# A change to a kernel

A Trainium2 kernel in Tile. Each change is traced through the code before it is run; then its result is given, and at the end why.

## The inputs

From the reference program:

~~~python
D_MODEL = 1024
BATCH = 1
SEQ = 512
DEPTH = 1
CHUNK = 64
N_MEM = 256
EPS = 1e-6
NEG_INF = -1e30
N_NORMS = 6
BRANCH_DIM = D_MODEL // 2
N_BRANCH = 3
HEAD_DIM = 64
A_Q_HEADS = BRANCH_DIM // HEAD_DIM
A_KV_HEADS = 2
A_GROUP = A_Q_HEADS // A_KV_HEADS
A_Q_DIM = A_Q_HEADS * HEAD_DIM
A_KV_DIM = A_KV_HEADS * HEAD_DIM
WINDOW = 128
WINDOW_CHUNKS = WINDOW // CHUNK
ATT_BLOCK = 128
SGU_CHUNK = 128
SGU_GROUPS = 4
SGU_DIM = BRANCH_DIM
SGU_GROUP_DIM = SGU_DIM // SGU_GROUPS
POOL_WINDOWS = (2, 4, 8, 16)
POOL_GROUPS = 4
POOL_DIM = BRANCH_DIM
POOL_GROUP_DIM = POOL_DIM // POOL_GROUPS
IN_SIZES = (A_Q_DIM, A_KV_DIM, A_KV_DIM, SGU_DIM, SGU_DIM, POOL_DIM, N_BRANCH * D_MODEL)
IN_DIM = A_Q_DIM + 2 * A_KV_DIM + 2 * SGU_DIM + POOL_DIM + N_BRANCH * D_MODEL
MEM_HEADS = 4
MEM_HEAD_DIM = 128
MEM_DIM = MEM_HEADS * MEM_HEAD_DIM
D_FF = 4 * D_MODEL
MLA_HEADS = 8
MLA_Q_RANK = 384
MLA_KV_RANK = 256
MLA_NOPE_DIM = 64
MLA_ROPE_DIM = 32
MLA_V_DIM = 64
FOX_HEADS = 8
def setup_inputs(seed=0):
    out = dict(first_inputs(seed))
    for name, value in second_inputs(seed + 1).items():
        if name != "x":
            out[name + "_2"] = value
    return out
def setup_inputs(seed=0):
    import zlib
    import numpy as np
    out = dict(_drawn_inputs(seed))
    spreads = {}
    factors = {'attn_sinks': 8.0,
     'b_ada_2': 8.0,
     'norm1_g_2': 8.0,
     'mla_qa_g_2': 8.0,
     'mla_kva_g_2': 8.0,
     'w_uq_2': 4.902,
     'mla_q_g_2': 8.0,
     'mla_k_g_2': 8.0,
     'fox_q_g_2': 8.0,
     'fox_k_g_2': 8.0,
     'b_f_2': 4.184,
     'norm2_g_2': 8.0}
    for name, (base, spread) in spreads.items():
        noise = np.random.default_rng([zlib.crc32(name.encode()), seed]).standard_normal(out[name].shape)
        drawn = base * np.exp(spread * noise) if base else spread * noise
        out[name] = __import__('jax').numpy.asarray(drawn.astype(out[name].dtype))
    for name, factor in factors.items():
        out[name] = (out[name] * factor).astype(out[name].dtype)
    return out
~~~

## The kernel

This version passes the check below. Parts that the changes do not touch are left out, as marked.

~~~python
import math
from contextlib import ExitStack
import numpy as np
import concourse.bass as bass
import concourse.tile as tile
from concourse import mybir
from concourse._compat import with_exitstack
import concourse._compat as _compat
def _warn_once_fixed(msg, *args, **kwargs):
    kwargs.pop("level", None)
    pass
_compat.warn_once_per_call_stack = _warn_once_fixed
_compat.log.warn_once_per_call_stack = _warn_once_fixed
try:
    import concourse.bass as _b
    _b.log.warn_once_per_call_stack = _warn_once_fixed
except Exception:
    pass
FT = mybir.dt.float32
FR = mybir.dt.float32r
BF = mybir.dt.bfloat16
F16 = mybir.dt.float16
I32 = mybir.dt.int32
U32 = mybir.dt.uint32
AF = mybir.ActivationFunctionType
OP = mybir.AluOpType
AX = mybir.AxisListType
PSUM = bass.MemoryType.PSUM
DRAM = bass.MemoryType.DRAM
S = 512
D = 1024
KT = 8
EPS = 1e-6
NEG = -1e30
P_LAYOUT = [
# ... lines 36 to 44 left out
P_N = _n
C_LAYOUT = [
# ... lines 47 to 54 left out
C_N = _n
# ... lines 56 to 58 left out
    def put(name, a):
        a = np.asarray(a, f)
        c[:, C_COL[name]:C_COL[name] + a.shape[1]] = a
# ... lines 62 to 80 left out
def pack_fm(w, tiles):
    k = w.shape[0] // 128
    cols = np.concatenate(tiles)
    a = w[:, cols].reshape(k, 128, len(tiles), 128)
    return np.ascontiguousarray(a.transpose(2, 1, 0, 3))
def rng_tiles(lo, hi):
    return [np.arange(i, i + 128) for i in range(lo, hi, 128)]
def col(v):
    return np.asarray(v).reshape(-1, 128).T
def lay_out(i):
    f = np.float32
    a = {}
    fm = lambda t: np.ascontiguousarray(t.reshape(t.shape[0], KT, 128).transpose(2, 1, 0))
    a["xT"] = fm(i["x"][0])
    a["memT"] = fm(i["mem"][0])
    w = i["w_in"][0]
    tiles = [np.concatenate([np.arange(j * 64, j * 64 + 64), np.arange((4 + j) * 64, (4 + j) * 64 + 64)]) for j in range(4)]
# ... lines 98 to 144 left out
    def put(name, b):
        b = np.asarray(b)
        b = b.reshape(128, -1)
        p[:, P_COL[name]:P_COL[name] + b.shape[1]] = b
# ... lines 149 to 161 left out
    gq, gk = i["mla_q_g_2"], i["mla_k_g_2"]
    z = lambda n: np.zeros(n, f)
    o = lambda n: np.ones(n, f)
    sw = lambda g: np.concatenate([g[80:96], g[64:80]])
    put("qa_e", np.concatenate([gq[:64], gq[64:], z(32)]))
    put("qb_e", np.concatenate([z(96), sw(gq)]))
# ... lines 168 to 177 left out
def tile_kernel(ctx, tc, I, out):
    nc = tc.nc
    V, A, G, T = nc.vector, nc.scalar, nc.gpsimd, nc.tensor
    per = ctx.enter_context(tc.tile_pool(name="per", bufs=1))
    dram = ctx.enter_context(tc.tile_pool(name="dram", bufs=1, space=DRAM))
    class Pools:
        pass
    pl = Pools()
    def open_psum(**bufs):
        st = ExitStack()
        pl.psum = st.enter_context(tc.tile_pool(name="psum", bufs=1, space=PSUM, reuse_waits="tile"))
        pl.banks = bufs
        return st
    def ps(name, tag, shape=(128, 512)):
        return pl.psum.tile(list(shape), FT, name=name, tag=tag, bufs=pl.banks[tag])
    x = per.tile([128, KT, S], FT, name="x")
    prm = per.tile([128, P_N], FT, name="prm")
    cst = per.tile([128, C_N], FT, name="cst")
    nc.sync.dma_start(x[:, 0], I["xT"][:, 0])
    nc.sync.dma_start(prm, I["params"])
    def P(name, j=0, n=1):
        return prm[:, P_COL[name] + j:P_COL[name] + j + n]
    def C(name, j=0, n=1):
        return cst[:, C_COL[name] + j:C_COL[name] + j + n]
    ident = C("ident", 0, 128)
    one = C("one")
    def g(name, dt=FT, shape=(128, 512)):
        return pl.g.tile(list(shape), dt, name=name, tag="g")
    def small(name, n, dt=FT):
        if n <= 8:
            return pl.sm.tile([128, n], dt, name=name, tag="s", bufs=40)
        return pl.sm.tile([128, n], dt, name=name, tag="sb", bufs=6)
    def split(h, l, src, scale=None, eng=None):
        if scale is None:
            A.activation(h, src, AF.Copy)
            (eng or V).tensor_tensor(l, src, h.bitcast(FT), op=OP.subtract)
        else:
            A.activation(h, src, AF.Copy, scale=scale)
            V.scalar_tensor_tensor(l, src, scale, h.bitcast(FT), op0=OP.mult, op1=OP.subtract)
    fillers = []
    pl.fill = .34
    count = [0]
    def fetch(ap, n=1024, eng=None, later_=None):
        r = pl.w.tile([128, 1024], FT, name="wr", tag="wr", bufs=pl.nr)
        nc.sync.dma_start(r[:, :n], ap)
        h = pl.w.tile([128, 1024], FR, name="wh", tag="wh", bufs=pl.nh)
        l = pl.w.tile([128, 1024], FR, name="wl", tag="wl", bufs=pl.nh)
        if later_ is None:
            split(h[:, :n], l[:, :n], r[:, :n], eng=eng)
        else:
            A.activation(h[:, :n], r[:, :n], AF.Copy)
            later_.append(lambda: V.tensor_tensor(l[:, :n], r[:, :n], h[:, :n].bitcast(FT), op=OP.subtract))
        count[0] += pl.fill
        if fillers and count[0] > .999:
            count[0] -= 1
            fillers.pop(0)()
        return h[:, :n], l[:, :n]
    events, clock = [], [0]
    def tick():
        clock[0] += 1
        while events and events[0][0] <= clock[0]:
            events.pop(0)[1]()
    def at_times(times, steps):
        events.extend([(clock[0] + after, f) for after, f in zip(times, steps)])
        events.sort(key=lambda e: e[0])
    def settle(done=None, c=None):
        while events and (done is None or c.start not in done):
            events.pop(0)[1]()
    def mm3(o, pairs, first=True, last=True):
        n = len(pairs)
        for j, ((wh, wl), (xh, xl)) in enumerate(pairs):
            T.matmul(o, wh, xh, start=first and j == 0, stop=False)
            T.matmul(o, wh, xl, start=False, stop=False)
            T.matmul(o, wl, xh, start=False, stop=last and j == n - 1)
            tick()
    def linear(w, X, tag="mm"):
        h, l = w if isinstance(w, tuple) else fetch(w, len(X) * 128)
        h = h.rearrange("p (k c) -> p k c", c=128)
        l = l.rearrange("p (k c) -> p k c", c=128)
        o = ps("acc", tag)
        mm3(o, [((h[:, j], l[:, j]), X[j]) for j in range(len(X))])
        return o
    def linear2(w, X):
        k = len(X)
        h, l = w if isinstance(w, tuple) else fetch(w, 2 * k * 128)
        h = h.rearrange("p (m k c) -> p m k c", m=2, k=k)
        l = l.rearrange("p (m k c) -> p m k c", m=2, k=k)
        for a in range(2):
            o = ps("acc", "mm")
            mm3(o, [((h[:, a, j], l[:, a, j]), X[j]) for j in range(k)])
            yield o
    def ss_cols(o, sq, rhs):
        for t in range(sq.shape[-1] // 128):
            T.matmul(o[:, t], sq[:, t * 128:(t + 1) * 128], rhs, start=True, stop=True)
    def rsqrt_mean(dst, src, n, inv):
        v = small("vv", n)
        V.tensor_scalar(v, src, inv, EPS, op0=OP.mult, op1=OP.add)
        G.tensor_tensor(dst, v, mhalf[:, :n], op=OP.pow)
    def turned(o, src, rows=0):
        T.transpose(o, src, ident[rows:, rows:])
    def ss_turned(dst, o, sq, w):
        for t in range(sq.shape[-1] // 128):
            turned(o[:, t * 128:(t + 1) * 128], sq[:, t * 128:(t + 1) * 128])
        V.tensor_reduce(dst, o[:, :sq.shape[-1]].rearrange("p (c n) -> p c n", n=w), axis=AX.X, op=OP.add)
    def bcast(r, name, tag="tp", nt=4):
        o = ps(name, tag)
        for t in range(nt):
            turned(o[:, t * 128:(t + 1) * 128], r[:, t:t + 1].to_broadcast([128, 128]))
        return o
    def token_rstd(sq, dim, nt=4, name="rs", tag="tp"):
        o = ps(name + "_p", tag)
        r = small(name, nt)
        if nt == 4:
            v = small("rs_", nt)
            ss_turned(v, o, sq, 128)
        else:
            v = o[:, :nt]
            ov = o[:, :nt].rearrange("p (t c) -> p t c", c=1)
            ss_cols(ov, sq, one)
        rsqrt_mean(r, v, nt, 1.0 / dim)
        return r
    class SumSq:
        def __init__(self, width=512, tag="sq"):
            self.acc, self.width, self.tag = None, width, tag
        def add(self, src):
            if self.width == 256:
                q = pl.bd.tile([128, 256], FT, name="sq", tag=self.tag, bufs=3)
            else:
                q = g("sq")
            A.activation(q, src, AF.Square)
            if self.acc is None:
                self.acc = q
            else:
                G.tensor_tensor(self.acc, self.acc, q, op=OP.add)
    st1 = ExitStack()
    pl.sm = st1.enter_context(tc.tile_pool(name="small", bufs=1))
    pl.w = st1.enter_context(tc.tile_pool(name="weights", bufs=1))
    pl.nr, pl.nh = 3, 4
    stg1 = ExitStack()
    pl.bd = stg1.enter_context(tc.tile_pool(name="boundary", bufs=1))
    pl.g = stg1.enter_context(tc.tile_pool(name="generic", bufs=32))
    sta = ExitStack()
    adp = sta.enter_context(tc.tile_pool(name="ada", bufs=1))
    st_ps = open_psum(mm=4, sc=2, tp=2)
    ada = {}
    def ada_unit(c, k):
        def run():
            r = pl.w.tile([128, 1024], FT, name="wr", tag="wr", bufs=pl.nr)
            nc.sync.dma_start(r, I["w_ada"][k * 128:(k + 1) * 128, c * 1024:(c + 1) * 1024])
            if k == 0:
                ada[c] = adp.tile([128, 1024], FT, name="adaacc", tag="adaacc", bufs=1)
# ... lines 329 to 337 left out
    ALL = slice(0, 512)
    pl.tag2 = "tp"
    HALVES = (slice(0, 256), slice(256, 512))
    def run(rests):
        f = rests.pop(0)
        if f:
            f()
    class Gained:
        def __init__(self, j0):
            self.j0, self.X, self.R, self.ss, self.done = j0, [], None, {}, set()
        def take(self, k, c=ALL):
# ... lines 349 to 351 left out
            gain = P("g_norm", self.j0 + k)
            A.activation(h[:, c], x[:, k, c], AF.Copy, scale=gain)
            if k == 0:
                self.ss[c.start] = SumSq(c.stop - c.start, "sq2")
# ... lines 356 to 358 left out
            def rest():
                V.scalar_tensor_tensor(l[:, c], x[:, k, c], gain, h[:, c].bitcast(FT), op0=OP.mult, op1=OP.subtract)
            return rest
        def sums(self, c=ALL):
            self.r = token_rstd(self.ss[c.start].acc, D, nt=(c.stop - c.start) // 128, name="nr", tag=pl.tag2)
        def finish(self, c=ALL):
            n = (c.stop - c.start) // 128
            rp = bcast(self.r, "nrb", nt=n, tag=pl.tag2)
            if self.R is None:
                self.R = g("R")
            V.tensor_copy(self.R[:, c], rp[:, :n * 128])
            return self.R
    class Collect:
        def __init__(self, j0, c=ALL):
            self.j0, self.c, self.n = j0, c, c.stop - c.start
            self.ys, self.ss = {}, SumSq(self.n)
        def take(self, m, o, keep):
            self.ss.add(o)
            A.activation(keep, o, AF.Copy, scale=P("g_norm", self.j0 + m))
            self.ys[m] = keep
        def sums(self):
            self.r = token_rstd(self.ss.acc, D, nt=self.n // 128, name="pr")
        def finish(self, then):
            rp = bcast(self.r, "prb", nt=self.n // 128)[:, :self.n]
            rests = []
            for k in range(KT):
                t = g("pt_")[:, :self.n]
                V.tensor_tensor(t, self.ys[k], rp, op=OP.mult)
                V.tensor_tensor(x[:, k, self.c], x[:, k, self.c], t, op=OP.add)
                rests.append(then(k, self.c))
                if len(rests) > (self.n == 256):
                    run(rests)
            while rests:
                run(rests)
    def there_and_back(w, first=()):
        held = list(first)
        for m in range(KT):
            if m >= len(held):
                held.append(fetch(w[m]))
            yield HALVES[0], m, held[m]
        for m in range(KT - 1, -1, -1):
            yield HALVES[1], m, held[m] if m >= KT - 4 else fetch(w[m])
    def part(X, c):
        return [(h[:, c], l[:, c]) for h, l in X]
    def norms(times, y, n, c):
        def start(f, *a):
            return lambda: f(*a)
        steps = [start(n.sums, c), start(n.finish, c)]
        if y is not None:
            steps = [y.sums, start(y.finish, n.take)] + steps
        at_times(times, steps)
    def linears_halved(ws_, n):
        os_ = [ps("acc", "mm" if i < 4 else "sc") for i in range(len(ws_))]
        for c in HALVES:
            settle(n.done, c)
            for w, o in zip(ws_, os_):
                parts = [[p.rearrange("p (k c) -> p k c", c=128) for p in hl]
                         for hl in ([w] if isinstance(w, tuple) else w)]
                nk = KT // len(parts)
                mm3(o[:, c], [((parts[j // nk][0][:, j % nk], parts[j // nk][1][:, j % nk]), p)
                              for j, p in enumerate(part(n.X, c))])
        return os_
# ... lines 421 to 427 left out
    n0 = Gained(0)
    for k in range(KT):
        n0.take(k)()
    X = n0.X
    identr = per.tile([128, 128], FR, name="identr")
    V.tensor_copy(identr, ident)
    identb = per.tile([128, 128], BF, name="identb")
    V.tensor_copy(identb, ident)
    maskw = per.tile([128, 256], BF, name="maskw")
    G.memset(maskw, 0.0)
    G.memset(maskw[0:64, 192:256], NEG)
    G.memset(maskw[64:128, 0:64], NEG)
    maskc = per.tile([128, 128], BF, name="maskc")
    io = per.tile([128, 128], FT, name="io")
    G.iota(io, pattern=[[1, 128]], base=0, channel_multiplier=-1, allow_small_or_imprecise_dtypes=True)
    V.tensor_scalar(maskc, io, 0.0, NEG, op0=OP.is_gt, op1=OP.mult)
    mhalf = per.tile([128, 64], FT, name="mhalf")
    G.memset(mhalf, -0.5)
    mod = per.tile([128, 48], FT, name="mod")
    silc = per.tile([128, 8], FT, name="silc")
    first_p = [linear(w, X) for w in w_first[:1]]
    n0.sums()
    R = n0.finish()
    first_p += [linear(w, X) for w in w_first[1:]]
    st2 = ExitStack()
    br = st2.enter_context(tc.tile_pool(name="branches", bufs=1))
    def proj_in(m):
        return linear(I["w_in"][m], X)
    def branch_tiles():
        h = br.tile([128, 4, 512], FR, name="bh", tag="bh", bufs=2)
        l = br.tile([128, 4, 512], FR, name="bl", tag="bl", bufs=2)
        return h, l
# ... lines 460 to 467 left out
    def gelu_in(o):
        z = g("suz")
        V.tensor_tensor(z, o, R, op=OP.mult)
        A.activation(z, z, AF.Gelu_apprx_tanh)
        return z
# ... lines 473 to 481 left out
        A.activation(z, o, AF.Square, accum_out=ss)
        r = small("rsv", 1)
        rsqrt_mean(r, ss, 1, 1.0 / 512)
        V.scalar_tensor_tensor(z, o, r, gs, op0=OP.mult, op1=OP.mult)
        vn.append(z)
    yh, yl = branch[1] = branch_tiles()
    for c in range(4):
# ... lines 489 to 492 left out
        V.tensor_tensor(z.rearrange("p (n i) -> p n i", n=4), o.rearrange("p (n i) -> p n i", n=4),
                        bs[:, c:c + 1].to_broadcast([128, 4, 128]), op=OP.add)
        V.tensor_tensor(z, z, u[c], op=OP.mult)
        split(yh[:, c], yl[:, c], z)
    A.activation(silc, P("c", 0, 8), AF.Tanh, scale=0.5)
    V.scalar_tensor_tensor(silc, silc, 1.0, P("c", 0, 8), op0=OP.add, op1=OP.mult)
    V.tensor_scalar(silc, silc, 0.5, None, op0=OP.mult)
# ... lines 500 to 503 left out
    for m in range(5):
        o = proj_in(m)
        d = g("qk")
        V.tensor_tensor(d, o, R, op=OP.mult)
        q.append(d)
    kk = q.pop()
    o = proj_in(5)
    vf = g("vf")
    V.tensor_tensor(vf, o, R, op=OP.mult)
# ... lines 513 to 515 left out
    vt = g("vt")
    A.activation(vt, vt_p, AF.Copy)
    yh, yl = branch[0] = branch_tiles()
    soft = {}
    def win_scores(n, kv):
# ... lines 521 to 523 left out
        for pr in range(2):
            s = ps("s", "sc").rearrange("p (a k) -> p a k", a=2)
            for a in range(2):
                j = 2 * pr + a
                T.matmul(s[:, a, c0:], q[j][rows, n * 128:(n + 1) * 128],
                         kk[rows, (n - 1) * 128 + c0:(n + 1) * 128], start=True, stop=False)
                T.matmul(s[:, a, c0:], identb, maskw[:, c0:], start=False, stop=True)
            sk = P("sinks", 4 * kv + 2 * pr, 2)
            mx = small("mx", 2)
# ... lines 533 to 550 left out
    def win_values(n):
        kbs = [1] if n == 0 else [0, 1]
        pts = {}
        for kv in range(2):
            for kb in kbs:
# ... lines 556 to 561 left out
                else:
                    A.activation(pts[kv, kb], pp, AF.Copy)
        o = ps("o", "tp")
        for kb in kbs:
# ... lines 566 to 576 left out
    NG = 8
# ... lines 578 to 580 left out
    def gate(j):
        if j >= len(order):
            return
        n, m = order[j]
        o = proj_in(18 + n * 8 + m)
        t = br.tile([128, 512], FT, name="gate", tag="gate", bufs=NG)
        V.tensor_tensor(t, o, R, op=OP.mult)
        A.activation(t, t, AF.Tanh, scale=0.5)
        gate_of[n, m] = t
# ... lines 590 to 609 left out
    for gi, w in enumerate((2, 4, 8, 16)):
        o = proj_in(14 + gi)
        c = br.tile([128, 528], FT, name="pc", tag="pc", bufs=2)
# ... lines 613 to 616 left out
        while step < w:
            lo += step
            b = br.tile([128, 528], FT, name="pb", tag="pb", bufs=2)
# ... lines 620 to 622 left out
        d = g("pd")
        V.scalar_tensor_tensor(d, a[:, 16:], 1.0 / w, c[:, 16:], op0=OP.mult, op1=OP.subtract)
        f = small("pf", 16)
        V.tensor_tensor(f, a[:, 16:32], C("poolinv", gi * 16, 16), op=OP.mult)
# ... lines 627 to 632 left out
    M = []
# ... lines 634 to 649 left out
    mp_ = st2.enter_context(tc.tile_pool(name="mem", bufs=1, reuse_waits="tile"))
    mem = mp_.tile([128, KT, 256], FT, name="mem")
    nc.sync.dma_start(mem, I["memT"])
    MX = []
    mh = mp_.tile([128, KT, 256], FR, name="mh_")
    ml = mp_.tile([128, KT, 256], FR, name="ml_")
# ... lines 656 to 660 left out
    Rm = mp_.tile([128, 256], FT, name="Rm")
    rms = []
    def mem_norm():
        rms.append(token_rstd(mss.acc, D, nt=2, name="nmr"))
        rm_p = bcast(rms[0], "nmb", nt=2)
        V.tensor_copy(Rm, rm_p[:, :256])
    mk = mp_.tile([128, 4, 256], FT, name="mk")
    mv = mp_.tile([128, 2, 512], FT, name="mv")
    n2 = Gained(16)
    at_times((3, 5, 10, 50, 55), [mem_norm, y1.sums, lambda: y1.finish(n2.take), n2.sums, n2.finish])
    pl.fill = 0
# ... lines 672 to 694 left out
    X = n2.X
    sc_m = 1.0 / math.sqrt(128)
    OM = []
    qms, pms = {}, {}
    def mem_query(hd):
        o = linear(I["w_q_mem"][hd], X)
        qms[hd] = g("qm")
        settle()
        V.tensor_tensor(qms[hd], o, n2.R, op=OP.mult)
    def mem_scores(hd):
        p = pms[hd] = mp_.tile([128, 4, 256], FT, name="pm", tag="pm", bufs=2)
# ... lines 706 to 751 left out
    pl.tag2 = "sc"
# ... lines 753 to 770 left out
    X, R = n4.X, n4.R
    st2.close()
    pl.fill = 0
    st3 = ExitStack()
    tab = st3.enter_context(tc.tile_pool(name="tables", bufs=1, reuse_waits="tile", side="right"))
    st2 = ExitStack()
    ff = st2.enter_context(tc.tile_pool(name="ffn", bufs=1, reuse_waits="tile"))
    yacc = ff.tile([128, KT, 512], FT, name="yacc")
    MAGIC = 12582912.0
# ... lines 780 to 782 left out
        V.tensor_scalar(ang, posf, invf, None, op0=OP.mult)
        kq = g("kq")
        V.tensor_scalar(kq, ang, 1.0 / (2.0 * math.pi), MAGIC, op0=OP.mult, op1=OP.add)
        V.tensor_scalar(kq, kq, MAGIC, None, op0=OP.subtract)
# ... lines 787 to 794 left out
        A.activation(cs, ang, AF.Sin, scale=0.5)
# ... lines 796 to 798 left out
    def table(sn, cs, a, b, sgn, more, name):
        bc = small("bc", 1)
        V.tensor_tensor(bc, b, sgn, op=OP.mult)
        ac = a
        if more is not None:
            ac = small("ac", 1)
            V.tensor_tensor(ac, a, more, op=OP.mult)
        t = tab.tile([128, 512], FT, name=name, tag=name)
        V.tensor_scalar(t, cs, ac, None, op0=OP.mult)
        V.scalar_tensor_tensor(t, sn, bc, t, op0=OP.mult, op1=OP.add)
        tabs[name] = t
    def rotary_tables():
        posi = g("posi", I32)
        nc.sync.dma_start(posi, bass.AP(tensor=I["pos"].tensor, offset=I["pos"].offset, ap=[[0, 128], [1, 512]]))
        posf = g("posf")
        V.tensor_copy(posf, posi)
        sn, cs = trig(posf, C("invf_e"))
        table(sn, cs, P("qa_e"), P("qb_e"), C("sgn_e"), P("ka_e"), "tq_e")
        sn, cs = trig(posf, C("invf_o"))
        table(sn, cs, P("qa_o"), P("qb_o"), C("sgn_o"), P("ka_o"), "tq_o")
        table(sn, cs, P("kpa"), P("kpb"), C("sgn_o"), None, "tk")
    pl.fill = 1
    for gr in range(4):
        U = []
        for m in range(8):
# ... lines 824 to 828 left out
            h = ff.tile([128, 512], FR, name="uh", tag="uh", bufs=10)
            l = ff.tile([128, 512], FR, name="ul", tag="ul", bufs=10)
# ... lines 831 to 845 left out
    class Modulated:
        def __init__(self, gname, sh, scl):
            self.g1 = small("g1", 8)
            self.sh = sh
            V.scalar_tensor_tensor(self.g1, mod[:, scl * 8:scl * 8 + 8], 1.0, P(gname, 0, 8), op0=OP.add, op1=OP.mult)
            self.X, self.ss, self.done = [], {}, set()
        def take(self, k, c=ALL):
            if c.start not in self.ss:
                self.ss[c.start] = SumSq(c.stop - c.start, "sq2")
            self.ss[c.start].add(x[:, k, c])
        def sums(self, c=ALL):
            self.r = token_rstd(self.ss[c.start].acc, D, nt=(c.stop - c.start) // 128, name="mr", tag=pl.tag2)
        def finish(self, c=ALL):
# ... lines 859 to 861 left out
            for k in range(KT):
                if len(self.X) == k:
                    self.X.append(pl.X())
                t = pl.bd.tile([128, 256], FT, name="mt", tag="mt", bufs=3)
# ... lines 866 to 876 left out
    def fetch_u(ap):
        r = pl.w.tile([128, 1024], FT, name="wr", tag="wr", bufs=pl.nr)
        nc.sync.dma_start(r, ap)
        parts = []
        for c in (slice(0, 512), slice(512, 1024)):
            h, l = (ff.tile([128, 512], FR, name=n, tag=n, bufs=10) for n in ("uh", "ul"))
            split(h, l, r[:, c])
            parts.append((h, l))
        return parts
    pl.X = lambda: (g("xh", FR), g("xl", FR))
# ... lines 887 to 903 left out
    X = m1.X
# ... lines 905 to 907 left out
    at = st2.enter_context(tc.tile_pool(name="attn", bufs=1, reuse_waits="tile"))
    x1 = dram.tile([128, KT, S], FT, name="x1")
    nc.sync.dma_start(x1, x)
    fq, fk = [x[:, m] for m in range(4)], [x[:, 4 + m] for m in range(4)]
    rf = at.tile([128, 64], FT, name="rf", tag="rf")
    vfox = at.tile([128, 4, 512], FT, name="vfox")
    sums = []
    def fox_sums():
        m, s = sums.pop(0)
        fp_ = ps("fss", "tp")
        v = small("fss_", 8)
        ss_turned(v, fp_, s, 64)
        rsqrt_mean(rf[:, m * 8:m * 8 + 8], v, 8, 1.0 / 64)
# ... lines 921 to 937 left out
    class LowRank:
        def __init__(self, gname, dim, name):
            self.gname, self.dim, self.name, self.parts, self.ss = gname, dim, name, [], SumSq()
        def take(self, o):
            h, l = g(self.name + "h", FR), g(self.name + "l", FR)
            split(h, l, o, P(self.gname, len(self.parts)))
            self.ss.add(o)
            self.parts.append((h, l))
        def finish(self):
            r = at.tile([128, 4], FT, name=self.name + "r", tag=self.name + "r")
            o = ps("lr_p", "tp")
            v = small("lr_", 4)
            ss_turned(v, o, self.ss.acc, 128)
            rsqrt_mean(r, v, 4, 1.0 / self.dim)
            return r
# ... lines 953 to 957 left out
    CKV, CQ = ckv.parts, cq.parts
# ... lines 959 to 963 left out
    A.activation(sq, o, AF.Square, scale=C("kpe"))
# ... lines 965 to 976 left out
    krot = at.tile([128, 512], FT, name="krot")
# ... lines 978 to 982 left out
    for m in range(4):
        o = ps("acc", "mm")
        mm3(o, [((h[:, m, k], l[:, m, k]), CKV[k]) for k in range(2)])
        zz = at.tile([128, 512], FT, name="kn", tag="kn", bufs=4)
        V.tensor_tensor(zz, o, Rckv, op=OP.mult)
# ... lines 988 to 994 left out
    vmla = at.tile([128, 4, 512], FT, name="vmla")
# ... lines 996 to 1004 left out
    rk = at.tile([128, 32], FT, name="rk", tag="rk")
    rsqrt_mean(rk, ks, 32, 1.0 / 96)
    fc = at.tile([8, 512], FT, name="fc", tag="fc")
    nfc = at.tile([8, 512], FT, name="nfc", tag="nfc")
# ... lines 1009 to 1019 left out
        A.activation(e, e, AF.Exp, scale=-1.0)
        V.tensor_scalar(d, e, 2.0, None, op0=OP.add)
        V.reciprocal(d, d)
        V.tensor_tensor(e, e, d, op=OP.mult)
        V.tensor_tensor(d, e, e, op=OP.mult)
# ... lines 1025 to 1027 left out
        V.scalar_tensor_tensor(pz, pz, 1.0, e, op0=OP.add, op1=OP.mult)
        V.tensor_scalar(z, z, 0.0, None, op0=OP.min)
        V.scalar_tensor_tensor(z, pz, -2.0, z, op0=OP.mult, op1=OP.add)
        return z, tri
    def forget_sums(z, tri):
        cp = ps("fc_p", "tp")
        for t in range(4):
            T.matmul(cp[:8, t * 128:], z[:, t * 8:(t + 1) * 8], tri[:, :512 - t * 128],
                     start=t == 0, stop=t == 3, skip_group_check=True)
        A.activation(fc, cp[:8], AF.Copy)
        A.activation(nfc, cp[:8], AF.Copy, scale=-1.0)
# ... lines 1039 to 1042 left out
    SEG = [0, 128, 384, 768]
    PSEG = [0, 512, 896, 1152]
    ATT = {}
    def start_head(i):
        p = at.tile([128, 1280], FT, name="ap", tag="ap", bufs=AP)
        if i % 2 == 0:
            sums_[i // 2] = small("asm", 8).rearrange("p (t a) -> p t a", a=2)
        ATT[i] = (p, small("anm", 4), sums_[i // 2])
# ... lines 1051 to 1064 left out
    def turn_keys(i, n_):
        p = ATT[i][0]
        if i not in PT:
            PT[i] = at.tile([128, 1280], FT, name="apt", tag="apt", bufs=2)
# ... lines 1069 to 1080 left out
    def scale_out(j):
        r = sums_.pop(j)
        V.reciprocal(r, r)
        RS[j] = at.tile([128, 512], FT, name="ox", tag="ox", bufs=1)
        A.activation(RS[j].rearrange("p (t a c) -> p t a c", t=4, a=2),
                     r[:, :, :, None].to_broadcast([128, 4, 2, 64]), AF.Copy)
    def values(j):
# ... lines 1088 to 1092 left out
        rb = at.tile([128, 512], FT, name="ob", tag="ob", bufs=2)
# ... lines 1094 to 1101 left out
        def rest():
            V.tensor_tensor(rb, o, rb, op=OP.mult)
            O[j] = g("oh", FR), g("ol", FR)
            split(*O[j], rb)
# ... lines 1106 to 1108 left out
    AP = 3
# ... lines 1110 to 1112 left out
    RX = {}
    def fox_scale(i):
        j = (i - 8) // 2
        for k, c0 in enumerate((j * 8, 32 + j * 8)):
            RX[i, k] = g("rx")
            A.activation(RX[i, k].rearrange("p (t c) -> p t c", c=64),
                         rf[:, c0:c0 + 8, None].to_broadcast([128, 8, 64]), AF.Copy)
    def fox_norm(zt, rx, parts_):
        o = ps("fb_p", "tp")
        for t in range(4):
            turned(o[:, t * 128:(t + 1) * 128], rx[:, t * 128:(t + 1) * 128])
        for y, r, gain in parts_:
            if gain is None:
                V.tensor_tensor(y[r], zt[r], o[r], op=OP.mult)
            else:
                V.scalar_tensor_tensor(y[r], zt[r], gain[r], o[r], op0=OP.mult, op1=OP.mult)
    def queries_load(j):
        h, l = fetch(I["w_uq"][j], 768)
        wuq[j] = (h.rearrange("p (m k c) -> p m k c", m=2, k=3), l.rearrange("p (m k c) -> p m k c", m=2, k=3))
# ... lines 1132 to 1156 left out
        A.activation(s, qp, AF.Square, scale=C("real_o" if a else "real_e"))
# ... lines 1158 to 1169 left out
        V.tensor_tensor(v, v, rcq, op=OP.mult)
        V.tensor_tensor(v, v, rcq, op=OP.mult)
        rq = small("rq", 4)
        rsqrt_mean(rq, v, 4, 1.0 / 96)
        def rest():
            kh = g("kh")
            lo, hi = slice(0, 64), slice(64, 128)
            nr, rr = (hi, lo) if a else (lo, hi)
            V.tensor_tensor(kh[nr], kn[j][nr], kb_p[nr], op=OP.mult)
            V.tensor_tensor(kh[rr], krot[rr], kb_p[rr], op=OP.mult)
            V.scalar_tensor_tensor(rq, rq, 96.0 ** -0.5, rcq, op0=OP.mult, op1=OP.mult)
            Q[i] = (qh, kh, rq)
# ... lines 1182 to 1196 left out
    O = {}
# ... lines 1198 to 1247 left out
    values(7)
    later.pop()()
    st_ps.close()
    st_ps = open_psum(mm=5, tp=3)
    O = [O[j] for j in range(8)]
# ... lines 1253 to 1255 left out
    hx = hs.enter_context(tc.tile_pool(name="h2", bufs=1, reuse_waits="tile", side="right"))
    pl.X = lambda: (hx.tile([128, 512], FR, name="hh", tag="hh", bufs=8),
                    hx.tile([128, 512], FR, name="hl", tag="hl", bufs=8))
    pl.tag2 = "tp"
# ... lines 1260 to 1273 left out
    X = m2.X
    stg1.close()
    st_ps.close()
    NT, ND = 128, 384
    DENSE = slice(NT, 512)
    stg1 = ExitStack()
    pl.g = stg1.enter_context(tc.tile_pool(name="generic2", bufs=4, reuse_waits="tile"))
    sp = stg1.enter_context(tc.tile_pool(name="sparse", bufs=1, reuse_waits="tile"))
    st_ps = open_psum(mm=3, sc=3, tp=2)
    XD = part(X, DENSE)
    SP0, SPN, BUD, ST, CUT = 12, 40, 3.05, 3, 69
    THREE = range(2, 32, 3)
    AHEAD = [e for e in range(4, 128) if e % 4 < 2 or (e % 4 == 2 and e // 4 in THREE)]
    ROWS = {False: (1, 1, 1, 1, 1, 1, 1, 0), True: (1, 1, 0, 1, 1, 1, 0, 1)}
    FIRST = AHEAD + [0, 1, 2, 3, 6]
    NB = len(AHEAD)
    xd = dram.tile([128, 4, D], FT, name="xd")
    Gd = dram.tile([32, 128, 12, 4, 32], FT, name="Gd")
    stash = dram.tile([NB, 128, ND], FT, name="stash")
    def up(w, dst):
        h, l = w
        h = h.rearrange("p (k c) -> p k c", c=128)
        l = l.rearrange("p (k c) -> p k c", c=128)
        o = ps("acc", "mm")[:, :ND]
        mm3(o, [((h[:, j], l[:, j]), XD[j]) for j in range(KT)])
        A.activation(dst, o, AF.Gelu_apprx_tanh)
    def ua():
        return pl.g.tile([128, ND], FT, name="ua", tag="ua")
    st2 = ExitStack()
    rt = st2.enter_context(tc.tile_pool(name="route", bufs=1, reuse_waits="tile"))
    st4 = ExitStack()
    rs = st4.enter_context(tc.tile_pool(name="scores", bufs=1, reuse_waits="tile", side="right"))
    iota = C("iota", 0, 128)
    iota2 = rt.tile([128, 128, 2], F16, name="iota2")
    V.tensor_copy(iota2, iota[:, :, None].to_broadcast([128, 128, 2]))
    iotar = rt.tile([128, 16, 16], BF, name="iotar")
    V.tensor_copy(iotar, iota[:, :16, None].to_broadcast([128, 16, 16]))
    BIGN = -3.0e38
    v16s = [rt.tile([128, 16, 16], FT, name="v16", tag="v16", bufs=4) for _ in range(4)]
    i16s = [rt.tile([128, 16, 16], U32, name="i16", tag="i16", bufs=4) for _ in range(4)]
    for b in range(4):
        QP = []
        for m in range(b * 4, b * 4 + 4):
            o = first_p[m] if m < 3 else linear(I["w_pq"][m], X)
            z = rs.tile([128, 512], FT, name="qp", tag="qp", bufs=8)
            A.activation(z, o, AF.Copy)
            QP.append(z)
        skT = rs.tile([128, 4, 128], FT, name="skT", tag="skT", bufs=2)
        nc.sync.dma_start(skT, I["skT"][:, b * 4:b * 4 + 4])
        for tt in range(4):
            v16, i16 = v16s[tt], i16s[tt]
            o = ps("scp", "sc")
            sc = rs.tile([128, 4, 128], FT, name="scr", tag="scr", bufs=2)
            for a in range(4):
                T.matmul(o[:, a * 128:(a + 1) * 128], QP[a][:, tt * 128:(tt + 1) * 128], skT[:, a], start=True, stop=True)
            A.activation(sc.rearrange("p a n -> p (a n)"), o, AF.Copy)
            for a in range(4):
                hp = b * 4 + a
# ... lines 1332 to 1337 left out
    for tt in range(4):
        for q4 in range(2):
# ... lines 1340 to 1342 left out
            z = pl.g.tile([128, 512], FT, name="ua", tag="ua")
            A.activation(z, o, AF.Copy)
            nc.sync.dma_start(xd[:, tt, q4 * 512:(q4 + 1) * 512], z)
    g2d = dram.tile([128, D], FT, name="g2d")
    for q4 in range(2):
        o = ps("g2_p", "tp")
        for j in range(4):
            c = 40 + q4 * 4 + j
            turned(o[:, j * 128:(j + 1) * 128], mod[:, c:c + 1].to_broadcast([128, 128]))
        z = pl.g.tile([128, 512], FT, name="ua", tag="ua")
        A.activation(z, o, AF.Copy)
        nc.sync.dma_start(g2d[:, q4 * 512:(q4 + 1) * 512], z)
    htok = sp.tile([128, 1024], FT, name="htok")
    for q4 in range(2):
        o = ps("ht_p", "tp")
        for j in range(4):
            h, l = X[q4 * 4 + j]
            oj = o[:, j * 128:(j + 1) * 128]
            T.matmul(oj, h[:, :NT], identr, start=True, stop=False)
            T.matmul(oj, l[:, :NT], identr, start=False, stop=True)
        A.activation(htok[:, q4 * 512:(q4 + 1) * 512], o, AF.Copy)
    urow, vrow = (sp.tile([128, 128], I32, name=n) for n in ("urow", "vrow"))
    sgate, sdot = (sp.tile([128, 128], FT, name=n) for n in ("sgate", "sdot"))
    ysp = sp.tile([128, 1024], FT, name="ysp")
    v_rows = I["peer_v"].rearrange("a b d -> (a b) d")
    def row_of(table, rows, k):
        r = sp.tile([128, 1024], FT, name="row", tag="row", bufs=NROW)
        G.indirect_dma_start(out=r, out_offset=None, in_=table,
                             in_offset=bass.IndirectOffsetOnAxis(ap=rows[:, k:k + 1], axis=0))
        return r
    def sparse_dot(k, r):
        V.scalar_tensor_tensor(r, r, 1.0, htok, op0=OP.mult, op1=OP.mult, accum_out=sdot[:, k:k + 1])
        if k % 16 == 15:
            c = sdot[:, k - 15:k + 1]
            A.activation(c, c, AF.Gelu_apprx_tanh)
    def sparse_weight(h):
        c = slice(h * 16, h * 16 + 16)
        V.tensor_tensor(sgate[:, c], sgate[:, c], sdot[:, c], op=OP.mult)
    def sparse_add(k, r):
        if k == 0:
            V.tensor_scalar(ysp, r, sgate[:, 0:1], None, op0=OP.mult)
        else:
            V.scalar_tensor_tensor(ysp, r, sgate[:, k:k + 1], ysp, op0=OP.mult, op1=OP.add)
    NROW, LAG = 4, 3
    todo, due = [], []
    for k in range(144):
        if k < 128:
            todo.append((False, k))
        if k >= 16:
            todo.append((True, k - 16))
    def sparse(n=1):
        for _ in range(n):
            if todo:
                v, k = todo.pop(0)
                due.append((v, k, row_of(v_rows if v else I["peer_u_rows"], vrow if v else urow, k)))
            if due and (len(due) > LAG or not todo):
                v, k, r = due.pop(0)
                if v:
                    if k % 16 == 0:
                        sparse_weight(k // 16)
                    sparse_add(k, r)
                else:
                    sparse_dot(k, r)
    st4 = ExitStack()
    rg = st4.enter_context(tc.tile_pool(name="gates", bufs=1, reuse_waits="tile", side="right"))
    after_up = []
    ETs, GGs, stgs = {}, {}, {}
    def small3(name, dt=FT):
        return rt.tile([128, 128], dt, name=name, tag=name, bufs=1)
    def route(tt):
        v16, i16 = v16s[tt], i16s[tt]
        ib = rt.tile([128, 16, 16], BF, name="ib", tag="ib", bufs=1)
        V.tensor_copy(ib, i16)
        vp = v16.rearrange("p (h s) k -> p h s k", s=2)
        s1, s2 = vp[:, :, 0], vp[:, :, 1]
        cand = rt.tile([128, 8, 80], FT, name="cand", tag="cand", bufs=1)
        V.tensor_tensor(cand[:, :, 0:16], s1[:, :, 0:1].to_broadcast([128, 8, 16]), s2, op=OP.add)
        V.tensor_tensor(cand[:, :, 16:72].rearrange("p h (i j) -> p h i j", j=8),
                        s1[:, :, 1:8, None].to_broadcast([128, 8, 7, 8]),
                        s2[:, :, None, 0:8].to_broadcast([128, 8, 7, 8]), op=OP.add)
        V.tensor_tensor(cand[:, :, 72:80], s1[:, :, 8:16], s2[:, :, 0:1].to_broadcast([128, 8, 8]), op=OP.add)
        yield 1.1
        ts_ = rt.tile([128, 8, 16], FT, name="ts_", tag="ts_", bufs=1)
        pi = rt.tile([128, 8, 16], U32, name="pi", tag="pi", bufs=1)
        for h0 in range(0, 8, 2):
# ... lines 1428 to 1432 left out
            for h in two:
                V.match_replace(cand[:, h], ts_[:, h, 0:8], cand[:, h], BIGN)
            for h in two:
                V.max(ts_[:, h, 8:16], cand[:, h])
            for h in two:
                V.max_index(pi[:, h, 8:16], ts_[:, h, 8:16], cand[:, h])
            yield 1.5
        ex = sgate if tt == 0 else small3("ex")
        exv = ex.rearrange("p (h k) -> p h k", k=16)
        V.tensor_tensor(exv, ts_, ts_[:, :, 0:1].to_broadcast([128, 8, 16]), op=OP.subtract)
        A.activation(ex, ex, AF.Exp)
        pf, fl, w8, jj, ii = (small3(n) for n in ("pf", "fl", "w8", "jj", "ii"))
        V.tensor_copy(pf, pi.rearrange("p h k -> p (h k)"))
        V.tensor_scalar(fl, pf, 0.125, 1.4375, op0=OP.mult, op1=OP.subtract)
        V.tensor_scalar(fl, fl, MAGIC, MAGIC, op0=OP.add, op1=OP.subtract)
        V.tensor_scalar(w8, pf, 72.0, 0.0, op0=OP.subtract, op1=OP.max)
        V.scalar_tensor_tensor(ii, fl, 0.0, w8, op0=OP.max, op1=OP.add)
        V.scalar_tensor_tensor(jj, fl, -8.0, pf, op0=OP.mult, op1=OP.add)
        V.scalar_tensor_tensor(jj, jj, 8.0, w8, op0=OP.subtract, op1=OP.subtract)
        V.tensor_scalar(fl, pf, 8.0, 8.0, op0=OP.is_ge, op1=OP.mult)
        V.tensor_tensor(jj, jj, fl, op=OP.add)
        V.tensor_scalar(fl, pf, 16.0, 8.0, op0=OP.is_ge, op1=OP.mult)
        V.tensor_tensor(jj, jj, fl, op=OP.subtract)
        yield 2.0
        iv = ib.rearrange("p (h s) k -> p h s k", s=2)
        E = []
        for side, rank in ((0, ii), (1, jj)):
            rb = small3("rb", BF)
            V.tensor_copy(rb, rank)
            e = small3("e%d" % side)
            oh = rt.tile([128, 8, 16, 16], BF, name="oh", tag="oh", bufs=1)
            V.tensor_tensor(oh, rb.rearrange("p (h k) -> p h k", k=16)[:, :, None, :].to_broadcast([128, 8, 16, 16]),
                            iotar[:, None].to_broadcast([128, 8, 16, 16]), op=OP.is_equal)
            yield 1.3
            V.tensor_tensor(oh, oh, iv[:, :, side, :, None].to_broadcast([128, 8, 16, 16]), op=OP.mult)
            yield 2.2
            for n in (8, 4, 2):
                V.tensor_tensor(oh[:, :, :n], oh[:, :, :n], oh[:, :, n:2 * n], op=OP.add)
            V.tensor_tensor(e.rearrange("p (h k) -> p h k", k=16), oh[:, :, 0], oh[:, :, 1], op=OP.add)
            E.append(e)
            yield 1.3
        sm = small("gsm", 8)
        V.reduce_sum(sm, exv, axis=AX.X)
        V.reciprocal(sm, sm)
        V.tensor_tensor(exv, exv, sm[:, :, None].to_broadcast([128, 8, 16]), op=OP.mult)
        if tt == 0:
            V.scalar_tensor_tensor(pf, E[0], 128.0, E[1], op0=OP.mult, op1=OP.add)
            V.tensor_copy(urow, pf)
            V.scalar_tensor_tensor(fl, E[1], 128.0, E[0], op0=OP.mult, op1=OP.add)
            V.tensor_copy(vrow, fl)
            yield 1.2
            return
        et = rt.tile([128, 64, 2, 2], F16, name="et", tag="et", bufs=2)
        gsc = rt.tile([128, 128], FT, name="gsc", tag="gsc", bufs=2)
        def turn():
            tp_ = ps("rt_p", "sc")
            for j, src in enumerate((E[0], E[1], ex)):
                turned(tp_[:, j * 128:(j + 1) * 128], src)
            A.activation(et, tp_[:, :256].rearrange("p (a g t) -> p g a t", a=2, t=2), AF.Copy)
            A.activation(gsc, tp_[:, 256:384], AF.Copy, scale=16384.0)
        after_up.append(turn)
        yield 0
        gg = rt.tile([128, 64, 2, 2], F16, name="gg", tag="gg", bufs=2)
        gsv = gsc.rearrange("p (g t) -> p g t", t=2)
        V.tensor_copy(gg[:, :, 0], gsv)
        V.tensor_tensor(gg[:, :, 1], gsv, gg[:, :, 0], op=OP.subtract)
        ETs[tt], GGs[tt] = et, gg
        yield 0.3
    B8 = [128, 8, 128, 2]
    def by_token(v, g):
        return v[:, g:g + 4].rearrange("p g a t -> p (g a) t")[:, :, None, :].to_broadcast(B8)
    def gate_set(tt, bl, t8):
        g = bl * 16 + t8 * 4
        o1, o2 = (rg.tile(B8, F16, name=n, tag=n, bufs=2) for n in ("oh1", "oh2"))
        V.tensor_tensor(o1, iota2[:, None].to_broadcast(B8), by_token(ETs[tt], g), op=OP.is_equal)
        V.tensor_tensor(o2.rearrange("p (g a) e t -> p g a e t", a=2),
                        o1.rearrange("p (g a) e t -> p g a e t", a=2)[:, :, 1:2].to_broadcast([128, 4, 2, 128, 2]),
                        by_token(GGs[tt], g).rearrange("p (g a) e t -> p g a e t", a=2), op=OP.mult)
        def products():
            if t8 == 0:
                stgs[0] = rg.tile([128, 128, 32], FT, name="stg", tag="stg", bufs=2)
            stg = stgs[0]
            for g4 in range(2):
                gp = ps("gp", ("tp", "sc")[g4]).rearrange("p (t e) -> p t e", t=4)
                for a in range(4):
                    j, t = 2 * (2 * g4 + a // 2), a % 2
                    T.matmul(gp[:, a], o1[:, j, :, t], o2[:, j, :, t], start=True, stop=False)
                    T.matmul(gp[:, a], o1[:, j, :, t], o2[:, j + 1, :, t], start=False, stop=True)
                t4 = t8 * 8 + g4 * 4
                A.activation(stg[:, :, t4:t4 + 4].rearrange("p e t -> p t e"), gp, AF.Copy, scale=1.0 / 16384)
            if t8 == 3:
                nc.sync.dma_start(Gd[:, :, tt * 4 - 4 + bl].rearrange("g p e t -> p g e t"),
                                  stg.rearrange("p (g e) t -> p g e t", e=4))
        after_up.append(products)
    def routing():
        yield from route(0)
        nxt = route(1)
        for c in nxt:
            yield c
            if c == 0:
                break
        for tt in range(1, 4):
            now, nxt = nxt, route(tt + 1) if tt < 3 else iter(())
            if tt == 1:
                for _ in range(3):
                    yield next(nxt)
            yield from now
            for bl in range(4):
                for t8 in range(4):
                    gate_set(tt, bl, t8)
                    yield 2.3
                    c = next(nxt, None)
                    if c is not None:
                        yield c
    steps = routing()
    loads, As = {}, {}
# ... lines 1549 to 1551 left out
    in_order.__enter__()
    spent, lows = [0.0], []
    def ahead(i):
        e2 = FIRST[i]
        if i and i + 2 < len(FIRST):
            loads[i + 2] = fetch(I["peer_u"][FIRST[i + 2]], later_=lows)
        if i >= SP0 and i < NB:
            sparse((i - SP0 + 1) * SPN // (NB - SP0) - (i - SP0) * SPN // (NB - SP0))
        while spent[0] < BUD * (i + 1 - ST):
            c = next(steps, None)
            if not c:
                break
            spent[0] += c
        while lows:
            lows.pop(0)()
        t = ua()
        up(loads.pop(i), t)
        if i < NB:
            nc.sync.dma_start(stash[i], t)
        else:
            As[e2 // 4, e2 % 4] = t
        while after_up:
            after_up.pop(0)()
    for i in range(CUT):
        ahead(i)
# ... lines 1577 to 1580 left out
    ex_ = st2.enter_context(tc.tile_pool(name="experts", bufs=1, reuse_waits="tile"))
    g2b = ex_.tile([128, D], FT, name="g2b")
    nc.sync.dma_start(g2b, g2d)
    rows_out = out.rearrange("(t p) d -> p t d", p=128)
    def back(tt):
        return x[:, 2 * tt:2 * tt + 2].rearrange("p a c -> p (a c)")
    def leave(tt, c, y):
        z = pl.g.tile([128, 512], FT, name="ua", tag="ua")
        xr = back(tt)[:, c]
        V.tensor_tensor(z, y, g2b[:, c], op=OP.mult)
        V.tensor_tensor(xr, xr, z, op=OP.add)
        nc.sync.dma_start(rows_out[:, tt, c], xr)
    def sparse_out():
        for half in range(2):
            c = slice(half * 512, half * 512 + 512)
            leave(0, c, ysp[:, c])
    Gs, Ws, VVs, ups = {}, {}, {}, {}
    def gates_load(gr):
        Gs[gr] = ex_.tile([128, 12, 4, 32], FT, name="Gt", tag="Gt", bufs=2)
        nc.sync.dma_start(Gs[gr], Gd[gr])
        for j in range(4):
            if gr * 4 + j in AHEAD:
                As[gr, j] = ua()
                nc.sync.dma_start(As[gr, j], stash[AHEAD.index(gr * 4 + j)])
    def up_load(gr, j):
        if gr * 4 + j in AHEAD:
            return
        ups[gr, j] = fetch(I["peer_u"][gr * 4 + j], eng=V)
    def up_now(gr, j):
        As[gr, j] = ua()
        up(ups.pop((gr, j)), As[gr, j])
    pend = []
    def weigh(gr, j):
        a = As.pop((gr, j))
        V.tensor_tensor(a.rearrange("p (b t) -> p b t", t=32), a.rearrange("p (b t) -> p b t", t=32),
                        Gs[gr][:, :, j], op=OP.mult)
        h = ex_.tile([128, ND], FR, name="ah", tag="ah", bufs=8)
        l = ex_.tile([128, ND], FR, name="al", tag="al", bufs=8)
        A.activation(h, a, AF.Copy)
        pend.append(lambda: V.tensor_tensor(l, a, h.bitcast(FT), op=OP.subtract))
        Ws[gr, j] = (h, l)
    def rest():
        while pend:
            pend.pop(0)()
    def down_load(n, eng=None):
        r = back(n % 4)
        nc.sync.dma_start(r, I["peer_v"][n])
        h = ex_.tile([128, 1024], FR, name="vh", tag="vh", bufs=4)
        l = ex_.tile([128, 1024], FR, name="vl", tag="vl", bufs=4)
        split(h, l, r, eng=eng)
        VVs[n] = (h, l)
    def down(n, todo_):
        vh, vl = VVs[n]
        wh, wl = Ws[n // 4, n % 4]
        for k, (w, v) in enumerate(((wh, vh), (wl, vh), (wh, vl))):
            for tt, half in todo_:
                T.matmul(kept[tt, half], w[:, tt * 128:(tt + 1) * 128], v[:, half * 512:half * 512 + 512],
                         start=n == 0 and k == 0, stop=n == 127 and k == 2, skip_group_check=True)
    UP, UPL, WEIGH = {1: 2, 4: 3}, {1: 2, 5: 3}, {1: 0, 3: 1, 5: 2, 7: 3}
# ... lines 1640 to 1691 left out
def kernel(**inputs):
# ... lines 1693 to 1696 left out
    arrays = {f"in_{n}_dram": np.ascontiguousarray(a) for n, a in lay_out({k: np.asarray(v) for k, v in inputs.items()}).items()}
    nc = _bacc.Bacc("TRN2", target_bir_lowering=False, num_devices=1)
    I = {n[3:-5]: nc.dram_tensor(n, a.shape, _mybir.dt.from_np(a.dtype), kind="ExternalInput").ap()
         for n, a in arrays.items()}
    out = nc.dram_tensor("out_0_dram", (S, D), FT, kind="ExternalOutput").ap()
# ... lines 1702 to 1707 left out
~~~

## The check

Each version is built for the chip and then run in the instruction-level simulator with its race detector on. The run must end, and the outputs must be finite and agree with the reference within bounds. A version can fail by a data race, a semaphore race, a deadlock, NaN or inf, wrong values, a read of memory that it has not written, or a refusal by the build. The simulator fills memory that was never written with NaN and refuses most reads of bytes that still belong to an earlier tile. Tile gives a tile its slot at its first write; tiles of one tag take their slots in the order in which the code first writes them, while other ready work may be reordered; a deadlock over slots is found when the kernel is built.

## Change 1, to the kernel above

~~~diff
--- before.py
+++ after.py
@@ -226,7 +226,7 @@
             split(h[:, :n], l[:, :n], r[:, :n], eng=eng)
         else:
             A.activation(h[:, :n], r[:, :n], AF.Copy)
-            later_.append(lambda: V.tensor_tensor(l[:, :n], r[:, :n], h[:, :n].bitcast(FT), op=OP.subtract))
+            later_.append(lambda e: e.tensor_tensor(l[:, :n], r[:, :n], h[:, :n].bitcast(FT), op=OP.subtract))
         count[0] += pl.fill
         if fillers and count[0] > .999:
             count[0] -= 1
@@ -431,14 +431,14 @@
     X = n0.X
     identr = per.tile([128, 128], FR, name="identr")
     V.tensor_copy(identr, ident)
-    identb = per.tile([128, 128], BF, name="identb")
+    identb = pl.bd.tile([128, 128], BF, name="identb")
     V.tensor_copy(identb, ident)
-    maskw = per.tile([128, 256], BF, name="maskw")
+    maskw = pl.bd.tile([128, 256], BF, name="maskw")
     G.memset(maskw, 0.0)
     G.memset(maskw[0:64, 192:256], NEG)
     G.memset(maskw[64:128, 0:64], NEG)
-    maskc = per.tile([128, 128], BF, name="maskc")
-    io = per.tile([128, 128], FT, name="io")
+    maskc = pl.bd.tile([128, 128], BF, name="maskc")
+    io = pl.bd.tile([128, 128], FT, name="io")
     G.iota(io, pattern=[[1, 128]], base=0, channel_multiplier=-1, allow_small_or_imprecise_dtypes=True)
     V.tensor_scalar(maskc, io, 0.0, NEG, op0=OP.is_gt, op1=OP.mult)
     mhalf = per.tile([128, 64], FT, name="mhalf")
@@ -1409,6 +1409,7 @@
     ETs, GGs, stgs = {}, {}, {}
     def small3(name, dt=FT):
         return rt.tile([128, 128], dt, name=name, tag=name, bufs=1)
+    TOPK = 1.5
     def route(tt):
         v16, i16 = v16s[tt], i16s[tt]
         ib = rt.tile([128, 16, 16], BF, name="ib", tag="ib", bufs=1)
@@ -1436,7 +1437,7 @@
                 V.max(ts_[:, h, 8:16], cand[:, h])
             for h in two:
                 V.max_index(pi[:, h, 8:16], ts_[:, h, 8:16], cand[:, h])
-            yield 1.5
+            yield TOPK
         ex = sgate if tt == 0 else small3("ex")
         exv = ex.rearrange("p (h k) -> p h k", k=16)
         V.tensor_tensor(exv, ts_, ts_[:, :, 0:1].to_broadcast([128, 8, 16]), op=OP.subtract)
@@ -1463,8 +1464,10 @@
             oh = rt.tile([128, 8, 16, 16], BF, name="oh", tag="oh", bufs=1)
             V.tensor_tensor(oh, rb.rearrange("p (h k) -> p h k", k=16)[:, :, None, :].to_broadcast([128, 8, 16, 16]),
                             iotar[:, None].to_broadcast([128, 8, 16, 16]), op=OP.is_equal)
+            w = rt.tile([128, 8, 16, 16], BF, name="wide", tag="wide", bufs=1)
+            A.activation(w, iv[:, :, side, :, None].to_broadcast([128, 8, 16, 16]), AF.Copy)
             yield 1.3
-            V.tensor_tensor(oh, oh, iv[:, :, side, :, None].to_broadcast([128, 8, 16, 16]), op=OP.mult)
+            V.tensor_tensor(oh, oh, w, op=OP.mult)
             yield 2.2
             for n in (8, 4, 2):
                 V.tensor_tensor(oh[:, :, :n], oh[:, :, :n], oh[:, :, n:2 * n], op=OP.add)
@@ -1557,13 +1560,15 @@
             loads[i + 2] = fetch(I["peer_u"][FIRST[i + 2]], later_=lows)
         if i >= SP0 and i < NB:
             sparse((i - SP0 + 1) * SPN // (NB - SP0) - (i - SP0) * SPN // (NB - SP0))
+        top = False
         while spent[0] < BUD * (i + 1 - ST):
             c = next(steps, None)
             if not c:
                 break
             spent[0] += c
+            top = top or c == TOPK
         while lows:
-            lows.pop(0)()
+            lows.pop(0)(G if top else V)
         t = ua()
         up(loads.pop(i), t)
         if i < NB:
~~~

### Trace

1. The diff, in order.
   - `fetch`: the deferred low-part closure takes an engine `e`; it reads `wr` and `wh` and writes `wl`.
   - Masks: `identb`, `maskw`, `maskc` and `io` move from pool `per` to `pl.bd`. They take 256 + 512 + 256 + 512 = 1536 B per partition.
   - `TOPK = 1.5` is a new name, and `yield 1.5` becomes `yield TOPK`.
   - `route`: a new BF tile `w`, tag `wide`, bufs=1, 8·16·16·2 = 4096 B, is written by ScalarE. The product `oh * iv` now reads `w`.
   - `ahead`: a flag `top` picks G or V for the deferred subtraction.
   - No PSUM bank and no hand-made semaphore is touched.

2. The closure's signature: is any closure called without an argument? The printed producer is `loads[i + 2] = fetch(I["peer_u"][FIRST[i + 2]], later_=lows)` and the printed consumer is `lows.pop(0)(G if top else V)`. `up_load` passes only `eng=V`, and `queries_load` passes neither. `lows` is bound by `spent, lows = [0.0], []`, after the omitted lines just before `in_order.__enter__()`, so those lines cannot append to it. `later.pop()()` in the attention part pops a different list, whose filling is partly left out. On the printed lines the calls match. Each closure binds its own `h`, `l`, `r`, because each `fetch` call has its own scope.

3. Legality of G for the subtraction. The operands `l`, `r` and `h.bitcast(FT)` are all SBUF tiles from `pl.w`, each `[128, 1024]`. The Trainium skill's PSUM page bars GpSimd from PSUM only, and none is involved here. `SumSq.add` runs `G.tensor_tensor` on 4-byte SBUF tiles of the same kind. The output dtype stays FR, so `l` still holds h's residual in the form the matmul consumes. Elementwise work splits over the cores by their own partitions, and the reader of `l` is TensorE, which waits through Tile. The writer of `h` is ScalarE, also tracked by Tile.

4. When is `top` true? Run with BUD = 3.05, ST = 3. For i = 0, 1, 2 the limit is at most 0, so no step is taken and V is used. At i = 3 the limit is 3.05: yields 1.1, 1.5, 1.5 give 4.1, and `top` is True. At i = 4 (limit 6.10) two more 1.5 yields give 7.1, again True. At i = 5 (limit 9.15) 2.0 and 1.3 give 10.4, False. The only yield equal to 1.5 is TOPK; the others are 0, 0.3, 1.1, 1.2, 1.3, 2.0, 2.2, 2.3. `top` is set to False before the loop, so an immediate break leaves it bound. Either value names an engine that can do the work, so a misjudgement costs only time.

5. Can the G choice close a wait cycle with the gathers? `row_of` puts indirect DMAs on G, with NROW = 4 and LAG = 3. The fourth gather is followed by the dot of the first; the fifth gather reuses that slot and waits on a dot emitted earlier. In `ahead`, `sparse(...)` precedes the `lows` loop, so G's subtraction may sit behind a gather that waits on V. That V work was emitted earlier and does not need this call's `wl`, which is first read by `up` two calls later. Are the gather indices ready? After i = 5, i = 6 reaches 12.6, i = 7 reaches 17.4, i = 8 reaches 18.7, and i = 9 resumes with 1.2, having emitted `urow`. SP0 = 12 comes later. All waits point backwards.

6. The `wl` slots: does changing engine alter first-write order? `ahead(1)` fetches entry 3 and `ahead(2)` entry 4, and each call empties `lows` before `up(loads.pop(i), t)` and before the next fetch. So entry i+2's `l` is first written before entry i+3's. With the printed `pl.nh` = 4, entry 4 reuses entry 0's slot, last read in `ahead(0)`. The order is the code's order, whichever engine writes.

7. The new tile `w`: shape, values, rank. `iv[:, :, side, :, None]` is `[128, 8, 16, 1]`, broadcast to `[128, 8, 16, 16]`: h steps 32 elements, rank steps 1, k steps 0. This is the very view the multiply took before, so `w[h, r, k]` = index of rank r, matching `oh`, whose axis 2 is rank through `iotar`. Three free dimensions on a ScalarE input already appear in the copy into `et`, whose input is `tp_[:, :256].rearrange("p (a g t) -> p g a t", a=2, t=2)`. `ib` holds the index outputs, integers below 128 in BF; Copy through fp32 and back to BF is exact. `oh` stays 0/1, so the products and the tree sum keep their values.

8. Lifetime of `w`. The write is emitted in `ahead(5)` for side 0 and the multiply comes in `ahead(6)`. Side 1's write comes in `ahead(7)`, after the multiply that frees the single slot. Could route(tt+1) write `wide` while route(tt) still needs it? `routing` advances route(2) only three yields early (1.1, 1.5, 1.5), short of the `oh` block, and by then route(1) has passed `yield 0`, beyond both sides. Later, `yield from now` finishes a route before `nxt` moves on. On ScalarE, `w` waits for `ib` and for the earlier multiply, both emitted before. No two generators overlap on this tag.

9. The masks in `pl.bd`: who reads them after that pool closes? Writers and names are unchanged: `V.tensor_copy(identb, ident)`, three `G.memset`, `G.iota`, `V.tensor_scalar(maskc, ...)`. The other printed `bd` tags are `sq2`, `mt` and `sq`, so no slot is shared. The pool leaves with `stg1.close()` after `X = m2.X`. The printed reader of `identb` and `maskw` is `win_scores`, long before. `maskc`'s readers are in left-out lines. After the close, the `htok` matmuls use `identr` and `turned` uses `ident`, both still in `per` tiles. Reuse of the freed bytes by `generic2` waits on tile releases.

10. Space. Before the close the move nets to nothing. Afterwards 1536 B are released and `wide` takes 4096 B, net +2560 B. Printed terms during routing:
    - x 16384; `wr`/`wh`/`wl` 45056; `ua` 8192; sparse 26624
    - route with `wide` 28928; gates 49152; `hh`/`hl` 32768
    - identr, mhalf, mod, silc 992; smalls about 2048

    These give about 210144 B. The SBUF page puts usable space at about 208 KiB, 212992 B. `prm` and `cst` come on top, and P_N and C_N are left out, so the total cannot be formed. The margin is narrow, and releasing the masks acts in the right direction. This stays the open risk.

11. Weighing. No race, cycle, stale read or value change was found in the printed lines. The riskiest new access is the multiply's read of `w`, closed by `A.activation(w, iv[:, :, side, :, None]...)`, emitted one yield earlier into a tracked tile. If the version fails, a build refusal for space would be met first. The forecast is a pass.

Verdict before the run: it passes the check (chance of passing: 78 in 100).

### Result

The version passed the check. It also gave the right result on a Trainium2 chip.

## Why change 1 passed

A near version deadlocked:

~~~text
DeadlockException: Deadlock detected!
Tile oh2_12349 (needed by I-12351, InstTensorTensor from kernel.py::1513) is waiting for a slot of tag 'oh2' (without tag= or offset=, a tile's tag is its name) of pool 'gates' (bufs=2); all of that tag's slots are held by wide_12276, wide_12278.
Tile wr_12626 (needed by I-12627, InstDMACopy from kernel.py::222) is waiting for a slot of tag 'wr' (without tag= or offset=, a tile's tag is its name) of pool 'weights' (bufs=3); all of that tag's slots are held by wr_12412, wr_12470, wr_12543.
If the tiles on a line above must be live at the same time, raise bufs= for their tag or give some of them another tag.
[cut]
~~~

From that version to this one:

~~~diff
--- before.py
+++ after.py
@@ -432,12 +432,12 @@
     identr = per.tile([128, 128], FR, name="identr")
     V.tensor_copy(identr, ident)
-    identb = per.tile([128, 128], BF, name="identb")
+    identb = pl.bd.tile([128, 128], BF, name="identb")
     V.tensor_copy(identb, ident)
-    maskw = per.tile([128, 256], BF, name="maskw")
+    maskw = pl.bd.tile([128, 256], BF, name="maskw")
     G.memset(maskw, 0.0)
     G.memset(maskw[0:64, 192:256], NEG)
     G.memset(maskw[64:128, 0:64], NEG)
-    maskc = per.tile([128, 128], BF, name="maskc")
-    io = per.tile([128, 128], FT, name="io")
+    maskc = pl.bd.tile([128, 128], BF, name="maskc")
+    io = pl.bd.tile([128, 128], FT, name="io")
     G.iota(io, pattern=[[1, 128]], base=0, channel_multiplier=-1, allow_small_or_imprecise_dtypes=True)
     V.tensor_scalar(maskc, io, 0.0, NEG, op0=OP.is_gt, op1=OP.mult)
@@ -1415,9 +1415,4 @@
         ib = rt.tile([128, 16, 16], BF, name="ib", tag="ib", bufs=1)
         V.tensor_copy(ib, i16)
-        wide = []
-        for side in range(2):
-            w = rg.tile([128, 8, 16, 16], BF, name="wide", tag="oh2", bufs=2)
-            A.activation(w, ib.rearrange("p (h s) k -> p h s k", s=2)[:, :, side, :, None].to_broadcast([128, 8, 16, 16]), AF.Copy)
-            wide.append(w)
         vp = v16.rearrange("p (h s) k -> p h s k", s=2)
         s1, s2 = vp[:, :, 0], vp[:, :, 1]
@@ -1461,4 +1456,5 @@
         V.tensor_tensor(jj, jj, fl, op=OP.subtract)
         yield 2.0
+        iv = ib.rearrange("p (h s) k -> p h s k", s=2)
         E = []
         for side, rank in ((0, ii), (1, jj)):
@@ -1469,6 +1465,8 @@
             V.tensor_tensor(oh, rb.rearrange("p (h k) -> p h k", k=16)[:, :, None, :].to_broadcast([128, 8, 16, 16]),
                             iotar[:, None].to_broadcast([128, 8, 16, 16]), op=OP.is_equal)
+            w = rt.tile([128, 8, 16, 16], BF, name="wide", tag="wide", bufs=1)
+            A.activation(w, iv[:, :, side, :, None].to_broadcast([128, 8, 16, 16]), AF.Copy)
             yield 1.3
-            V.tensor_tensor(oh, oh, wide[side], op=OP.mult)
+            V.tensor_tensor(oh, oh, w, op=OP.mult)
             yield 2.2
             for n in (8, 4, 2):
~~~

The delicate point is where the widened index copy lives while `routing` interleaves two routes with `gate_set`. The near version wrote both copies at the head of `route` into `rg` under `tag="oh2", bufs=2`. That is the tag in which `gate_set` puts `o2`.

With `tt == 1`, `yield next(nxt)` runs three times. It starts `route(2)`, whose two copies would fill the tag. Their releasing multiplies come after `yield 2.0`, and the generator reaches them only by further `next(nxt, None)` calls, placed between gate sets. A gate set's `o2` is therefore emitted before the instructions that free its slot. The message fits this order: `oh2_12349` waits while "all of that tag's slots are held by wide_12276, wide_12278". That these belong to `route(2)` is likely; the message does not say. The `wr_12626` line is likely a consequence.

Here `w = rt.tile(..., name="wide", tag="wide", bufs=1)` stands in pool `rt` under its own tag, written one yield before `V.tensor_tensor(oh, oh, w, op=OP.mult)`. Side 1's copy follows side 0's multiply. `route(2)`'s three early yields (1.1, 1.5, 1.5) stop short of it, and `route(1)` is by then at `yield 0`, past both sides.

The rule, that a tile waiting for a slot needs a release not queued behind it, comes from the message and the code's order.

The trace in hindsight. The forecast was right. Step 8 decided it: it asked whether another route could need `wide` while it was held, and closed that with the yield order. It did not consider sharing a tag with `gate_set`, which is what broke the near version; the separate tag that step 1 notes excludes that.

Recounted: 4.1, 7.1, 10.4, 12.6, 17.4 and 18.7 for i = 3 to 8, 28928 B for the route pool, 210144 B for the terms listed in step 10.

The pass settles step 10's space doubt and, for this build, the unseen `maskc` readers of step 9. Step 6's claim that entry 4 takes entry 0's slot rested on left-out first fetches and a guess about slot choice. The chip's right result was given separately.

To carry over. when, inside `tc.manual_schedule`, a generator's temporary shares a slot tag with work issued between its yields, check that its last read is emitted before that work needs its slot; a tag of its own, written one yield before its read, kept this one safe.
